# A change to a kernel

A Trainium2 kernel in raw Bass for eight cores. Each change is traced through the code before it is run; then its result is given, and at the end why.

## The inputs

From the reference program:

~~~python
D_MODEL = 2048
BATCH = 16
SEQ = 2048
DEPTH = 2
WIDTH_POOL = D_MODEL // 4
WIDTH_CONV = (3 * D_MODEL) // 8
WIDTH_SGU = D_MODEL - WIDTH_POOL - WIDTH_CONV
POOL_WINDOWS = (2, 4, 8, 16)
N_POOL_GROUPS = len(POOL_WINDOWS)
POOL_GROUP_DIM = WIDTH_POOL // N_POOL_GROUPS
CONV_WIDTH = 31
N_SGU_HEADS = 6
SGU_HEAD_DIM = WIDTH_SGU // N_SGU_HEADS
CHUNK = 128
D_FF = 4 * D_MODEL
IN_WIDTH = WIDTH_POOL + 2 * WIDTH_CONV + 2 * WIDTH_SGU
N_MOD = 6
LN_EPS = 1e-5
ALPHA = (2.0 * DEPTH) ** 0.25
BETA = (8.0 * DEPTH) ** -0.25
MOD_INIT = 0.5
kernel_name = 'hybrid_pool_conv_sgu_deepnorm_block'
def setup_inputs(seed: int = 0) -> dict:
    key = jax.random.key(seed)
    ks = jax.random.split(key, 24)
    f32 = jnp.float32
    nrm = lambda k, shape, s: jax.random.normal(k, shape, f32) * s
    L, D = DEPTH, D_MODEL
    return {
        'x': nrm(ks[0], (BATCH, SEQ, D), 1.0),
        'c': nrm(ks[1], (BATCH, D), 1.0),
        'w_mod': nrm(ks[2], (L, D, N_MOD * D), MOD_INIT * D ** -0.5),
        'b_mod': nrm(ks[3], (L, N_MOD * D), 0.02),
        'w_in': nrm(ks[4], (L, D, IN_WIDTH), D ** -0.5),
        'w_pool': nrm(ks[5], (L, N_POOL_GROUPS, POOL_GROUP_DIM, POOL_GROUP_DIM), POOL_GROUP_DIM ** -0.5),
        'ls_pool': 1.0 + nrm(ks[6], (L, WIDTH_POOL), 0.02),
        'conv_w': nrm(ks[7], (L, CONV_WIDTH, WIDTH_CONV), CONV_WIDTH ** -0.5),
        'conv_b': nrm(ks[8], (L, WIDTH_CONV), 0.02),
        'ln_conv_g': 1.0 + nrm(ks[9], (L, WIDTH_CONV), 0.02),
        'ln_conv_b': nrm(ks[10], (L, WIDTH_CONV), 0.02),
        'w_sgu': nrm(ks[11], (L, N_SGU_HEADS, CHUNK, CHUNK), CHUNK ** -0.5),
        'b_sgu': 1.0 + nrm(ks[12], (L, N_SGU_HEADS, CHUNK), 0.02),
        'ln_sgu_g': 1.0 + nrm(ks[13], (L, WIDTH_SGU), 0.02),
        'ln_sgu_b': nrm(ks[14], (L, WIDTH_SGU), 0.02),
        'w_out': nrm(ks[15], (L, D, D), BETA * D ** -0.5),
        'ln_mix_g': 1.0 + nrm(ks[16], (L, D), 0.02),
        'ln_mix_b': nrm(ks[17], (L, D), 0.02),
        'w_ff1': nrm(ks[18], (L, D, D_FF), D ** -0.5),
        'w_ff2': nrm(ks[19], (L, D_FF, D), BETA * D_FF ** -0.5),
        'ln_ff_g': 1.0 + nrm(ks[20], (L, D), 0.02),
        'ln_ff_b': nrm(ks[21], (L, D), 0.02),
    }
~~~

## The kernel

This version passes the check below. Parts that the changes do not touch are left out, as marked.

~~~python
import numpy as np
import concourse.bass as bass
import concourse.mybir as mybir
from concourse.bass_utils import run_bass_kernel_spmd
from contextlib import ExitStack
F32 = mybir.dt.float32
BF16 = mybir.dt.bfloat16
U8 = mybir.dt.uint8
I32 = mybir.dt.int32
AF = mybir.ActivationFunctionType
ALU = mybir.AluOpType
D = 2048
KC = 16
T = 512
L_ALL = 2
SEQ = 2048
UE = 4096
ZE = 4096
CE = 2560
KE = 2048
NCV = 12
PIECE = 2048
NPIECE = 8
SPARE = {"v": (8,), "c": (12,), "k": (16,), "f": (20, 24, 28, 32, 36, 40)}
ALPHA = (2.0 * L_ALL) ** 0.25
EPS = 1e-5
EPSM = EPS / (ALPHA * ALPHA)
NCORES = 8
NGC = 192
NMU = NGC // 2
U_A, U_GV, U_ZU, U_OUT, U_F1, U_F2 = 0, 2, 8, 11, 19, 51
NU = 83
NSU = 56
NPASS = 4
NHX = 4
COL = {1: 0, 2: 1, 5: 2, 6: 3, 7: 4, 3: 5, 4: 6}
PPN = (("lncg", 6), ("lncb", 6), ("lnsg", 6), ("lnsb", 6), ("ls", 4),
       ("lnmg", 16), ("lnmb", 16), ("lnfg", 16), ("lnfb", 16), ("cb", 48))
NPP = L_ALL * sum(n for _, n in PPN)
HALO = 4
HW = 64 + HALO
SHM, S1M, GMA, SHF, S1F, GFA = range(6)
NBANK = 6
SUMB, SQB = 6, 7
class Sem:
    def __init__(self, h):
        self.h, self.n = h, 0
class Events:
    def __init__(self, old):
        self.old, self.new = old, {}
    def up(self, sem, by, *names):
        sem.n += by
        for name in names:
            assert name not in self.new, name
            self.new[name] = (sem.h, sem.n)
        return sem.h, by
    def at(self, name):
        if self.old is None:
            return None
        return self.old[name]
class Engine:
    def __init__(self, e, ev):
        self.e, self.ev, self.seen = e, ev, {}
    def wait_ge(self, name):
        got = self.ev.at(name)
        if got is not None and self.seen.get(got[0].name, 0) < got[1]:
            self.e.wait_ge(got[0], got[1])
            self.seen[got[0].name] = got[1]
class Plan:
    def __init__(self, npair):
        self.npair = npair
        self.raw = []
        self.units = []
        self.begin, self.end = {}, {}
        self.rr = 0
        self.uses = [0] * NBANK
        self.turns = {}
        self.f = 0
        self.ln = 0
        self.held = {}
        self.windows, self.shut = [], {}
    def lend(self, part, *names):
        self.windows.append([part, len(self.raw), names, None, None])
    def take_back(self, part, key):
        w = [w for w in self.windows if w[0] == part][-1]
        w[3:] = [len(self.raw), key]
        self.shut.setdefault(key, [])
    def bank(self):
        i = self.rr % NBANK
        self.rr += 1
        self.uses[i] += 1
        return i, self.uses[i]
    def turn(self, buf, *names):
        was = self.turns.get(buf, ())
        self.turns[buf] = names
        return was
    def unit(self, kind, g, store=False):
        i = len(self.units)
        self.units.append((kind, g, store))
        self.begin.setdefault(len(self.raw), []).append(i)
        return i
    def done(self, i, *names):
        self.end.setdefault(len(self.raw), []).append((i, names))
    def add(self, *step):
        self.raw.append(step)
# ... lines 106 to 173 left out
    def __init__(self, items, s0, s1):
        self.items, self.s0, self.s1, self.done = items, s0, s1, 0
    def pump(self, i):
        want = len(self.items) * (i + 1 - self.s0) / float(self.s1 - self.s0)
        while self.done < len(self.items) and self.done < want:
            self.items[self.done]()
            self.done += 1
    def flush(self):
        while self.done < len(self.items):
            self.items[self.done]()
            self.done += 1
def make_plan(npair):
    P = Plan(npair)
    NP_ = L_ALL * npair
    def mod(u):
        i = P.unit("m", u)
        P.done(i, ("mod_pe", u))
        P.add("mod", u, i, P.bank())
    def stat(n, sub, b, oc, pos):
        si = pos % 2
        sqt = (si, P.turn(("sq", si), ("acq", n, sub, b, pos))) if pos > 0 else None
        prev = P.first.get(b)
        if pos == 0:
            P.first[b] = oc
        P.add("stat", n, sub, b, oc, pos, prev, sqt)
    P.first = {}
    def stats():
        i = P.ln
        P.ln += 1
        return i, P.turn("stat", ("ln_last", i)), P.turn(("t", 0), ("recip", i))
    def main_ln(n, sub, b, extra):
        idx = []
        def begin():
            idx.append(stats())
        items = [lambda: None, lambda: (begin(), P.add("sa", n, sub, b, idx[0])),
                 lambda: P.add("sb", idx[0], float(D), 1), lambda: None, lambda: P.add("sc", idx[0][0])]
        for kc in range(KC):
            items.append(lambda kc=kc: P.add("norm", n, sub, b, kc, idx[0][0]))
            if extra[kc] is not None:
                items.append(extra[kc])
        return items
    def ln_mix(n, b):
        return main_ln(n, 0, b, [lambda kc=kc: P.add("h", n, 1, b, kc) for kc in range(KC)])
    def ln_ff(n, b):
        extra = [None] * KC
        for q in range(4):
            extra[q * 4 + 3] = lambda q=q: P.add("park", n, b, q)
        return main_ln(n, 1, b, extra)
    def hstream(n):
        def ld(i):
            P.add("hld", n, i, P.turn(("hx", i % NHX), ("h", n, 0, i // KC, i % KC)))
        def use(i):
            P.add("huse", n, i)
            if i + NHX < 2 * KC:
                ld(i + NHX)
        return [lambda: [ld(i) for i in range(NHX)]] + [lambda i=i: use(i) for i in range(2 * KC)]
    def plain_ff(n):
        return n % npair == 0
    def pair(n):
# ... lines 233 to 235 left out
        ticks, att, bgs = [], {}, []
        def at(t, fn):
            att.setdefault(t, []).append(fn)
        def held(key, kind, g, begin):
            if begin:
                P.held[key] = P.unit(kind, g)
            return P.held[key]
        def gate(b, c):
            i = held("in", "w", l * NU + U_GV + c, b == 0)
            P.add("gate", n, b, c, i, P.bank(), P.turn(("ft", b), ("val", n, b, c)))
        def val(b, c):
            i = P.held["in"]
            if b == 1:
                P.done(i, ("val_pe", n, 1, c))
            P.add("val", n, b, c, i, P.bank(), P.turn(("hp", b), ("hs", n, b, c)))
        def cload(u):
            keep = 1 if l == 0 else 0
            P.add("cload", n, u, "cast" if p <= keep else "load", p == keep)
        def conv(u):
            P.add("conv", n, u, P.bank(), P.turn(("co", u % 2), ("cs", n, u)))
            if u + 2 < NCV:
                cload(u + 2)
        def csq(b, c):
            P.add("csq", n, b, c, P.turn(("hp", c % 2), ("cstat", n, b, c)))
        cln = {}
        def cstats(b, c):
            if c == 0:
                cln[b] = stats()
            P.add("cstat", n, b, c, cln[b])
        def conv_ln(b):
            def two(c):
                for k in (c, c + 1):
                    P.add("cnorm", n, b, k, cln[b][0], P.turn(("at", k % 2), ("silu", n, b, k)))
                for k in (c, c + 1):
                    P.add("silu", n, b, k)
            return [lambda: P.add("sb", cln[b], 768.0, 0), lambda: None, lambda: P.add("sc", cln[b][0])] + [
                lambda c=c: two(c) for c in range(0, 6, 2)]
        def pool(b, g):
            i = held("in", "w", l * NU + U_A + g // 2, g % 2 == 0 and b == 0)
            if g % 2 == 1 and b == 1:
                P.done(i, ("a_pe", n, b, g))
            P.add("a", n, b, g, i, P.bank(), P.turn(("at", b), ("pooled", n, b, g), ("ahalo", n, b, g)),
                  P.turn(("ft", 0), ("pooled", n, b, g)), P.turn(("ft", 1), ("pooled", n, b, g)))
        def zv(b, tb, i3):
            i = held("z", "z", l * 3 + i3, b == 0 and tb == 0)
            if b == 1 and tb == 3:
                P.done(i, ("zv_pe", n, b, tb, i3))
            P.add("zv", n, b, tb, i3, i, P.bank())
        def zu(b, h):
            i = held("in", "w", l * NU + U_ZU + h // 2, h % 2 == 0 and b == 0)
            if h % 2 == 1 and b == 1:
                P.done(i, ("zu_pe", n, b, h))
            P.add("zu", n, b, h, i, P.bank())
        def out(b, oc, begin, end):
            i = held("out", "w", l * NU + U_OUT + oc // 2, begin)
            if end:
                P.done(i, ("out_pe", n, b, oc))
            bank = P.bank()
            P.add("out", n, b, oc, i, bank)
            P.add("resid", n, 0, b, oc, bank, 0, True)
            stat(n, 0, b, oc, oc)
        def ff1(b, q, i, half, unit, names):
            j = half * 8 + i
            f = P.f % 2
            P.f += 1
            if names:
                P.done(unit, ("ff1_pe", n, q, b, j), *names[1:])
            P.add("ff1", n, q, b, j, half, unit, P.bank(), f, P.turn(("ft", f), ("f", n, q, b, j)))
        def ff2(b, q, i, half, unit, names):
            oc = half * 8 + i
            if names:
                P.done(unit, ("ff2_pe", n, q, b, oc), *names[1:])
            bank = P.bank()
            P.add("ff2", n, q, b, oc, half, unit, bank)
            P.add("resid", n, 1, b, oc, bank, q, q == NPASS - 1)
            if q == NPASS - 1:
                stat(n, 1, b, oc, 2 * i + half)
        def prep(su, unit):
            P.add("prep", l, su, unit, su % 2, P.turn(("st", su % 2), ("sstored", l, su)))
        def ff1_plain(q):
            def tick(i, b, half, begin, end):
                g = l * NU + U_F1 + q * 8 + i
                kind = "w" if q == 0 else "f"
                unit = held("ff", kind, g, begin)
                su = (q - 1) * 8 + i
                ff1(b, q, i, half, unit, end and ((0,) if q == 0 else (0, ("astored", l, su), ("prep", l, su))))
                if begin and q > 0:
                    prep(su, unit)
                if q == 0 and not plain and b == 1 and half == 1:
                    P.add("fcomb", n, q, i)
# ... lines 326 to 334 left out
        def ff2_plain(q):
            def tick(i, k):
                b, half = k % 2, k // 2
                g = l * NU + U_F2 + q * 8 + i
                su = 24 + q * 8 + i
                unit = held("ff", "f", g, k == 0)
                ff2(b, q, i, half, unit, (0, ("astored", l, su), ("prep", l, su)) if k == 3 else None)
                if k == 0:
                    prep(su, unit)
            for i in range(8):
                for k in range(4):
                    ticks.append(lambda i=i, k=k: tick(i, k))
        class Block:
            def __init__(self, typ, q, i):
                self.typ, self.q, self.i = typ, q, i
                self.su = (q - 1) * 8 + i if typ == 1 else 24 + q * 8 + i
                self.key = (n, typ, q, i)
# ... lines 352 to 383 left out
        def chain(blocks):
            order = []
            for k, blk in enumerate(blocks):
                order += [(blk, 2), (blk, 5)]
                if k:
                    order += [(blocks[k - 1], 7), (blocks[k - 1], 6)]
                order += [(blk, 1), (blk, 4), (blk, 3)]
            order += [(blocks[-1], 7), (blocks[-1], 6)]
            for blk, m in order:
                ticks.append(lambda blk=blk, m=m: blk.product(m))
# ... lines 394 to 414 left out
                        at(49 + 2 * tb + b, lambda b=b, tb=tb: P.add("zfin", n, b, tb))
        for h in range(6):
            for b in range(2):
                ticks.append(lambda b=b, h=h: zu(b, h))
                at(57 + 2 * h + b, lambda b=b, h=h: P.add(
                    "sgu", n, b, h, P.bank(), P.turn(("ft", b), ("sgu", n, b, h))))
        for c in range(6):
            at(36 + c, lambda c=c: csq(0, c))
            at(37 + c, lambda c=c: cstats(0, c))
            at(53 + c, lambda c=c: csq(1, c))
            at(54 + c, lambda c=c: cstats(1, c))
        assert len(ticks) == 68
        bgs.append(Bg(conv_ln(0), 43, 52))
        bgs.append(Bg(conv_ln(1), 60, 69))
        if n == 0:
            for oc in range(KC):
                for b in range(2):
                    ticks.append(lambda b=b, oc=oc: out(b, oc, oc % 2 == 0 and b == 0, oc % 2 == 1 and b == 1))
            at(99, lambda: [f() for f in ln_mix(n, 0)])
        else:
            for b in range(2):
                for oc in range(KC):
                    ticks.append(lambda b=b, oc=oc: out(b, oc, oc % 2 == 0, oc % 2 == 1))
# ... lines 438 to 495 left out
    P.nt = P.nr = 0
# ... lines 497 to 506 left out
        for kc in range(KC):
# ... lines 508 to 514 left out
def build_program(npair):
    P = make_plan(npair)
    steps = P.steps()
    old = None
    for _ in range(2):
        nc, old = emit(npair, P, steps, old)
    return nc
def emit(npair, P, steps, old):
    nc = bass.Bass("TRN2", target_bir_lowering=False, dynamic_dma_scratch_size=4096)
    ntile = 2 * npair
    def dram(name, shape, dt, kind):
        return nc.dram_tensor(name, shape, dt, kind=kind).ap()
# ... lines 527 to 543 left out
    ev = Events(old)
    es = ExitStack()
    with es:
        def sem(name):
            return Sem(es.enter_context(nc.semaphore(name)))
        pe, act, dve, pool, sp = (Engine(e, ev) for e in (nc.tensor, nc.scalar, nc.vector, nc.gpsimd, nc.sync))
        pe_done, act_done, dve_done, pool_done = (sem(f"{x}_done") for x in ("pe", "act", "dve", "pool"))
# ... lines 551 to 568 left out
        ARENA = 225088
        arena = es.enter_context(nc.sbuf_tensor("arena", [128, ARENA], U8))[:, :]
        psum = es.enter_context(nc.psum_tensor("ps", [128, 8 * 512], F32))[:, :]
        banks = [psum[:, i * 512:(i + 1) * 512] for i in range(8)]
        cur = [0]
        def alloc(nbytes):
            lo = (cur[0] + 63) // 64 * 64
            cur[0] = lo + nbytes
            assert cur[0] <= ARENA, cur[0]
            return lo
        def view(lo, dt, n):
            return arena[:, lo:lo + n * (4 if dt in (F32, I32) else 2)].bitcast(dt)
        XO = [alloc(32768) for _ in range(2)]
        HO = [alloc(16384) for _ in range(2)]
# ... lines 583 to 587 left out
        YO = [alloc(16384) for _ in range(2)]
        HGO = [alloc(48 * HW * 2) for _ in range(2)]
        assert HGO[1] - HGO[0] == 48 * HW * 2
        VGO = [alloc(1024) for _ in range(2)]
        ATO = [alloc(528 * 4) for _ in range(2)]
        HPO = [alloc(1024) for _ in range(2)]
        COO = [alloc(1024) for _ in range(2)]
        assert cur[0] <= end_f
        cur[0] = end_f
        VLO = [HX0, HX0 + 6144]
        WKO = HX0 + 13312
        RG = alloc(NPIECE * PIECE)
        sq = [view(alloc(2048), F32, 512) for _ in range(2)]
        ACO = alloc(8192)
        acc = [view(ACO, F32, 512), view(ACO + 4096, F32, 512)]
        acq = [view(ACO + 2048, F32, 512), view(ACO + 6144, F32, 512)]
        rbuf = [view(ACO + 2048 * i, F32, 512) for i in range(4)]
        CVO = [HX0 + 8192, ACO - 2048]
        tb_ = [view(alloc(2048), F32, 512) for _ in range(2)]
        tmpa = tb_[0]
        ft = [view(alloc(528 * 4), F32, 528) for _ in range(2)]
# ... lines 609 to 631 left out
        yT = [view(o, BF16, KC * T).rearrange("p (k t) -> p k t", t=T) for o in YO]
        fT = [view(F0 + b * 16384, BF16, KC * T).rearrange("p (k t) -> p k t", t=T) for b in range(2)]
        hX = [view(HX0 + m * 8192, BF16, 8 * T).rearrange("p (k t) -> p k t", t=T) for m in range(3)]
        fX = [view(FX0 + m * 8192, BF16, 8 * T).rearrange("p (k t) -> p k t", t=T) for m in range(3)]
        hx_in_buf = [view(HX0 + 16384 + i * 2048, F32, T) for i in range(NHX)]
        cvw = [view(o, BF16, CE) for o in CVO]
        sums = [view(FX0 + i * 10240, BF16, 5120).rearrange("p (m t) -> p m t", t=1024) for i in range(2)]
        hg = view(HGO[0], BF16, 2 * 48 * HW).rearrange("p (b g t) -> p b g t", b=2, t=HW)
        vln = [view(o, BF16, 4 * 768).rearrange("p (b f) -> p b f", f=768) for o in VLO]
        aT = [view(o, F32, 528) for o in ATO]
        hp = [view(o, BF16, 512) for o in HPO]
        co = [view(o, BF16, 512) for o in COO]
        ppo, o = {}, 0
        for nm, cnt in PPN:
            ppo[nm] = (o, cnt)
            o += L_ALL * cnt
        def ppv(nm, l, i0=0, cnt=1):
            o_, per = ppo[nm]
            return pp[:, o_ + l * per + i0:o_ + l * per + i0 + cnt]
        def dsc(m, l, kc, b):
            a = ((l * 6 + m) * 16 + kc) * 2 + b
            return der[:, a:a + 1]
        def mod_at(m, l, kc):
            return ("mod", l * 48 + m * 8 + kc // 2)
        def home(p):
            return RG + p * PIECE if p < NPIECE else HX0 + (p - 8) * PIECE if p < 20 else F0 + (p - 20) * PIECE
        def slot(i, dt, lo, cnt):
            return view(home(P.place[i][0]) + lo, dt, cnt)
        def cbuf(u):
            return u % 2
        def ff1_last(n):
            return ("ff1_pe", n, NPASS - 1, 1, 15) if n % npair == 0 else ("prod", 6, n, 1, NPASS - 1, 7)
        def ff2_last(n):
            return ("ff2_pe", n, NPASS - 1, 1, 15) if n % npair == 0 else ("prod", 6, n, 2, NPASS - 1, 7)
        def operand(m, plain, extra, k):
            if m in (1, 6, 7):
                return extra[(1, 6, 7).index(m)][:, k, :]
            return plain[{2: 0, 5: 1, 4: 0, 3: 1}[m]][:, k + (8 if m in (5, 4) else 0), :]
        def cell(what, i):
            return {"11": (0, i), "12": (1, i), "21": (0, i + 8), "22": (1, i + 8)}[what]
        def vg(b, tb, i3):
            return view((YO[b] + 10240 + tb * 1024, HGO[b] + tb * 1024, VGO[b])[i3], F32, 256)
        def x_rows(n, b):
            return (b * npair + n % npair) * 128
        def pe_program():
            e = pe.e
            def take(bank):
                if bank[1] > 1:
                    pe.wait_ge(("free", bank[0], bank[1] - 1))
                return banks[bank[0]]
            for s in steps:
# ... lines 683 to 729 left out
                elif k == "cstat":
# ... lines 731 to 737 left out
                    names = [("cstat", n, b, c)] + ([("stats", ln)] if c == 5 else [])
                    e.matmul(banks[SQB], lhsT=oneb, rhs=hp[c % 2], start=(c == 0), stop=(c == 5)).then_inc(
                        *ev.up(pe_done, 1, *names))
                elif k == "sa":
# ... lines 742 to 746 left out
                    pe.wait_ge(("acq", n, sub, b, KC - 1))
                    e.matmul(banks[SQB], lhsT=onef, rhs=acq[b], start=True, stop=True).then_inc(
                        *ev.up(pe_done, 1, ("stats", ln), ("sa", n, sub, b)))
                elif k == "pmm":
# ... lines 751 to 753 left out
                    pe.wait_ge(("pooled", n, b, g))
                    e.matmul(ps, lhsT=wpb[:, g, :], rhs=yT[b][:, g, :], start=True, stop=True).then_inc(
                        *ev.up(pe_done, 1, ("full", *bank), ("pmm_pe", n, b, g)))
                elif k == "zv":
# ... lines 758 to 775 left out
                elif k == "out":
                    _, n, b, oc, i, bank = s
                    ps = take(bank)
                    pe.wait_ge(("unit", i))
                    wv = slot(i, BF16, (oc % 2) * 4096, 2048)
                    for kc in range(KC):
                        if kc < 4:
                            pe.wait_ge(("ypool", n, b, kc))
                        elif kc < 10:
                            pe.wait_ge(("silu", n, b, kc - 4))
                        else:
                            pe.wait_ge(("sgu", n, b, kc - 10))
                        m = e.matmul(ps, lhsT=wv[:, kc * 128:kc * 128 + 128], rhs=yT[b][:, kc, :], start=(kc == 0),
                                     stop=(kc == KC - 1))
                    m.then_inc(*ev.up(pe_done, 1, ("full", *bank), ("out_pe", n, b, oc)))
                elif k == "ff1":
                    _, n, q, b, j, half, i, bank, _, _ = s
                    ps = take(bank)
                    pe.wait_ge(("unit", i))
# ... lines 795 to 810 left out
                elif k == "prod":
# ... lines 812 to 815 left out
                    else:
                        ps = banks[bank[0]]
                        if m == 4:
                            pe.wait_ge(("sb", *key))
                        elif m == 3:
                            pe.wait_ge(("g", *key))
# ... lines 822 to 843 left out
        def act_program():
            e = act.e
            def h_op(n, sub, b, kc, src):
                l = n // npair
                msc, msh = ((S1M, SHM), (S1F, SHF))[sub]
                act.wait_ge(mod_at(msc, l, kc))
                act.wait_ge(mod_at(msh, l, kc))
                if sub == 1:
                    act.wait_ge(("zu_pe", n, b, 5))
                elif n > 0:
                    act.wait_ge(ff1_last(n - 1))
                names = [("h", n, sub, b, kc)]
                e.activation(out=hT[b][:, kc, :], in_=src, func=AF.Identity, scale=dsc(msc, l, kc, b),
                             bias=dsc(msh, l, kc, b)).then_inc(*ev.up(act_done, 1, *names))
            for s in steps:
# ... lines 859 to 878 left out
                elif k == "gate":
                    _, n, b, c, i, bank, was = s
                    act.wait_ge(("full", *bank))
                    for w in was:
                        act.wait_ge(w)
                    e.activation(out=ft[b][:, 0:T], in_=banks[bank[0]], func=AF.Sigmoid).then_inc(
                        *ev.up(act_done, 1, ("gate", n, b, c), ("free", *bank)))
                elif k == "a":
# ... lines 887 to 890 left out
                    act.wait_ge(("athalo", n, b, g))
                    e.activation(out=aT[b][:, 16:528], in_=banks[bank[0]], func=AF.Copy).then_inc(
                        *ev.up(act_done, 1, ("a", n, b, g), ("free", *bank)))
                elif k == "pmm":
# ... lines 895 to 897 left out
                    e.activation(out=yT[b][:, g, :], in_=banks[bank[0]], func=AF.Identity,
                                 scale=ppv("ls", n // npair, g), bias=0.0).then_inc(
                        *ev.up(act_done, 1, ("ypool", n, b, g), ("free", *bank)))
                elif k == "csq":
                    _, n, b, c, was = s
                    act.wait_ge(("ycload", n, b, c))
                    for w in was:
                        act.wait_ge(w)
                    e.activation(out=hp[c % 2], in_=yT[b][:, 4 + c, :], func=AF.Square).then_inc(
                        *ev.up(act_done, 1, ("csq", n, b, c)))
                elif k == "sb":
                    _, (ln, _, twas), nf, ec = s
                    act.wait_ge(("stats", ln))
                    for w in twas:
                        act.wait_ge(w)
                    e.activation(out=tmpa, in_=banks[SUMB], func=AF.Square, scale=1.0 / nf).then_inc(
                        *ev.up(act_done, 1, ("musq", ln)))
                    act.wait_ge(("var", ln))
                    act.wait_ge("cst")
                    e.activation(out=tmpa, in_=tmpa, func=AF.Sqrt, bias=cst[:, ec:ec + 1], scale=1.0).then_inc(
                        *ev.up(act_done, 1, ("std", ln)))
                elif k == "silu":
                    _, n, b, c = s
                    l = n // npair
                    act.wait_ge(("cnorm", n, b, c))
                    e.activation(out=yT[b][:, 4 + c, :].rearrange("q (s p) -> q p s", p=8),
                                 in_=aT[c % 2][:, 0:T].rearrange("q (p s) -> q p s", s=64), func=AF.Silu,
                                 scale=ppv("lncg", l, c), bias=ppv("lncb", l, c)).then_inc(
                        *ev.up(act_done, 1, ("silu", n, b, c)))
                elif k == "norm":
                    _, n, sub, b, kc, ln = s
                    l = n // npair
                    gn, bn = (("lnmg", "lnmb"), ("lnfg", "lnfb"))[sub]
                    act.wait_ge(("norm", n, sub, b, kc))
                    act.wait_ge("consts_in")
                    e.activation(out=xT[b][:, kc, :], in_=xT[b][:, kc, :], func=AF.Identity, scale=ppv(gn, l, kc),
                                 bias=ppv(bn, l, kc)).then_inc(*ev.up(act_done, 1, ("aff", n, sub, b, kc)))
                elif k == "park":
                    _, n, b, q = s
# ... lines 937 to 942 left out
                elif k == "zv":
# ... lines 944 to 947 left out
                    if i3 == 2 and tb > 0:
                        act.wait_ge(("zfin", n, b, tb - 1))
                    e.activation(out=vg(b, tb, i3), in_=banks[bank[0]][:, 0:256], func=AF.Gelu).then_inc(
                        *ev.up(act_done, 1, ("zv", n, b, tb, i3), ("free", *bank)))
                elif k == "zfin":
                    _, n, b, tb = s
                    sm = small[b * 4 + tb]
                    act.wait_ge(("vshift", n, b, tb))
                    act.wait_ge(("conv_pe", n, NCV - 2))
                    for w in P.shut[("vln", n)]:
                        act.wait_ge(w)
                    if n in (1, npair):
                        act.wait_ge(("ckept", n // npair, NCV - 2))
                    for i3 in range(3):
                        act.wait_ge(("zv", n, b, tb, i3))
                        names = [("zfin", n, b, tb)] if i3 == 2 else []
                        e.activation(out=vln[b][:, tb, i3 * 256:(i3 + 1) * 256], in_=vg(b, tb, i3), func=AF.Identity,
                                     scale=sm[:, 21:22], bias=sm[:, 22:23]).then_inc(*ev.up(act_done, 1, *names))
                elif k == "zu":
                    _, n, b, h, i, bank = s
                    act.wait_ge(("full", *bank))
                    act.wait_ge(("zfin", n, b, min(h, 3)))
                    e.activation(out=yT[b][:, 10 + h, :], in_=banks[bank[0]], func=AF.Gelu).then_inc(
                        *ev.up(act_done, 1, ("zu", n, b, h), ("free", *bank)))
                elif k == "stat":
                    _, n, sub, b, oc, pos, prev, sqt = s
                    act.wait_ge(("xf", n, sub, b, oc))
                    if pos == 0:
                        if n > 0 or sub > 0:
                            act.wait_ge(("sa", n, 0, b) if sub else ("sa", n - 1, 1, b))
                        e.activation(out=acq[b], in_=xT[b][:, oc, :], func=AF.Square).then_inc(
                            *ev.up(act_done, 1, ("sq", n, sub, b, 0)))
                    else:
                        for w in sqt[1]:
                            act.wait_ge(w)
                        e.activation(out=sq[sqt[0]], in_=xT[b][:, oc, :], func=AF.Square).then_inc(
                            *ev.up(act_done, 1, ("sq", n, sub, b, pos)))
                elif k == "ff1":
                    _, n, q, b, j, half, i, bank, f, was = s
                    act.wait_ge(("full", *bank))
                    for w in was:
                        act.wait_ge(w)
                    e.activation(out=ft[f][:, 0:T], in_=banks[bank[0]], func=AF.Square).then_inc(
                        *ev.up(act_done, 1, ("f_sq", n, q, b, j)))
                elif k == "e_sb":
                    _, key, bank, t, was = s
                    act.wait_ge(("prod", 2, *key))
                    for w in was:
                        act.wait_ge(w)
                    e.activation(out=tb_[t], in_=banks[bank[0]], func=AF.Copy).then_inc(
                        *ev.up(act_done, 1, ("sb", *key)))
                elif k == "e1":
                    _, what, key, bank, t, r, was = s
                    b, j = cell(what, key[3])
                    if what in ("21", "12"):
                        act.wait_ge(("prod", 4 if what == "21" else 3, *key))
                        for w in was:
                            act.wait_ge(w)
                        e.activation(out=rbuf[r], in_=banks[bank[0]], func=AF.Relu).then_inc(
                            *ev.up(act_done, 1, ("read", what, *key)))
                        act.wait_ge(("read", what, *key))
                    else:
                        act.wait_ge(("sum", what, *key))
                        e.activation(out=rbuf[r], in_=rbuf[r], func=AF.Relu).then_inc(
                            *ev.up(act_done, 1, ("relu", what, *key)))
                        act.wait_ge(("relu", what, *key))
                    e.activation(out=fT[b][:, j, :], in_=rbuf[r], func=AF.Square).then_inc(
                        *ev.up(act_done, 1, ("f1", what, *key)))
            for q in range(8):
                act.wait_ge(("park", L_ALL * npair - 1, q // 4, q % 4))
        def dve_program():
            e = dve.e
            def ins(i, *names):
                i.then_inc(*ev.up(dve_done, 1, *names))
            for s in steps:
# ... lines 1023 to 1061 left out
                elif k == "mod":
# ... lines 1063 to 1068 left out
                    e.scalar_tensor_tensor(
                        out=der[:, a:a + 4].rearrange("p (c b) -> p c b", b=2),
                        in0=banks[bank[0]][:, 0:4].rearrange("p (c b) -> p c b", b=2), scalar=sc,
                        in1=bmd[:, 2 * u:2 * u + 2].unsqueeze(2).to_broadcast([128, 2, 2]),
                        op0=ALU.mult, op1=ALU.add).then_inc(*ev.up(dve_done, 1, ("mod", u), ("free", *bank)))
                elif k == "val":
                    _, n, b, c, i, bank, was = s
                    dve.wait_ge(("full", *bank))
                    dve.wait_ge(("gate", n, b, c))
                    for w in was:
                        dve.wait_ge(w)
                    e.tensor_tensor(out=hp[b].rearrange("q (p s) -> q s p", s=64),
                                    in0=banks[bank[0]].rearrange("q (s p) -> q s p", p=8),
                                    in1=ft[b][:, 0:T].rearrange("q (s p) -> q s p", p=8), op=ALU.mult).then_inc(
                        *ev.up(dve_done, 1, ("val", n, b, c), ("free", *bank)))
                elif k == "conv":
                    _, n, u, bank, was = s
                    dve.wait_ge(("full", *bank))
                    for w in was:
                        dve.wait_ge(w)
                    e.tensor_tensor(out=co[u % 2].rearrange("q (g t) -> q g t", t=128),
                                    in0=banks[bank[0]].rearrange("q (g t) -> q g t", t=128),
                                    in1=ppv("cb", n // npair, u * 4, 4).unsqueeze(2).to_broadcast([128, 4, 128]),
                                    op=ALU.add).then_inc(*ev.up(dve_done, 1, ("conv", n, u), ("free", *bank)))
                elif k == "sb":
                    _, (ln, _, _), nf, ec = s
                    dve.wait_ge(("stats", ln))
                    dve.wait_ge(("musq", ln))
                    e.scalar_tensor_tensor(out=tmpa, in0=banks[SQB], scalar=1.0 / nf, in1=tmpa, op0=ALU.mult,
                                           op1=ALU.subtract).then_inc(*ev.up(dve_done, 1, ("var", ln)))
                elif k == "sc":
                    _, ln = s
                    dve.wait_ge(("std", ln))
                    e.reciprocal(out=banks[SQB], in_=tmpa).then_inc(*ev.up(dve_done, 1, ("recip", ln)))
                elif k == "cnorm":
                    _, n, b, c, ln, was = s
                    f = c % 2
                    for w in was:
                        dve.wait_ge(w)
                    e.scalar_tensor_tensor(out=aT[f][:, 0:T], in0=banks[SUMB], scalar=-1.0 / 768.0,
                                           in1=yT[b][:, 4 + c, :], op0=ALU.mult, op1=ALU.add).then_inc(
                        *ev.up(dve_done, 1, ("cmean", n, b, c)))
                    dve.wait_ge(("recip", ln))
                    dve.wait_ge(("cmean", n, b, c))
                    names = [("cnorm", n, b, c)] + ([("ln_last", ln)] if c == 5 else [])
                    e.tensor_tensor(out=aT[f][:, 0:T], in0=banks[SQB], in1=aT[f][:, 0:T], op=ALU.mult).then_inc(
                        *ev.up(dve_done, 1, *names))
                elif k == "a":
                    _, n, b, g, i, bank, _, was0, was1 = s
                    for w in was0 + was1:
                        dve.wait_ge(w)
                    dve.wait_ge(("a", n, b, g))
                    w, c, i2, src = 2 << g, 1, 0, aT[b]
                    while c < w:
                        dst = ft[i2 % 2]
# ... lines 1124 to 1131 left out
                    e.scalar_tensor_tensor(out=yT[b][:, g, :], in0=src[:, 16:528], scalar=1.0 / w,
                                           in1=aT[b][:, 16:528], op0=ALU.mult, op1=ALU.subtract).then_inc(
                        *ev.up(dve_done, 1, *names))
                    if edge:
                        dve.wait_ge("invc")
                        e.tensor_tensor(out=sm2, in0=src[:, 16:32], in1=invc[:, g * 16:(g + 1) * 16],
                                        op=ALU.mult).then_inc(*ev.up(dve_done, 1, ("pedge", n, b, g)))
                        dve.wait_ge(("pedge", n, b, g))
                        e.tensor_tensor(out=yT[b][:, g, 0:16], in0=sm2, in1=aT[b][:, 16:32],
# ... lines 1141 to 1153 left out
                elif k == "zfin":
# ... lines 1155 to 1157 left out
                    e.tensor_scalar(out=sm[:, 22:23], in0=sm[:, 18:19], scalar1=sm[:, 21:22], scalar2=-1.0,
                                    op0=ALU.mult, op1=ALU.mult).then_inc(*ev.up(dve_done, 1, ("vshift", n, b, tb)))
                elif k == "sgu":
                    _, n, b, h, bank, was = s
# ... lines 1162 to 1347 left out
        def pool_program():
            e = pool.e
            for s in steps:
# ... lines 1351 to 1358 left out
                elif k == "consts":
# ... lines 1360 to 1362 left out
                    e.affine_select(out=w3, in_=w3, pattern=[[0, 6], [1, 128]], compare_op=ALU.is_ge, fill=0.0,
                                    base=0, channel_multiplier=-1).then_inc(*ev.up(pool_done, 1, ("wsm", n)))
                    pool.wait_ge(("wsm", n))
                    e.tensor_copy(out=wmt.rearrange("p a t -> p (a t)"), in_=wsm).then_inc(
                        *ev.up(pool_done, 1, ("wmt", n)))
                    e.tensor_copy(out=wpb.rearrange("p a t -> p (a t)"), in_=wpf).then_inc(
                        *ev.up(pool_done, 1, ("wpb", n)))
                elif k == "hghalo":
                    _, n = s
                    for w in P.shut.get(("hg", n), ()):
                        pool.wait_ge(w)
                    if n > 0:
                        pool.wait_ge(ff2_last(n - 1))
                        if (n - 1) % npair == 0:
                            pool.wait_ge(("sstored", (n - 1) // npair, NSU - 1))
                            pool.wait_ge(("sstored", (n - 1) // npair, NSU - 2))
                        if n % npair:
                            pool.wait_ge(("hgsave", n - 1))
                    for b in range(2):
                        if n % npair == 0:
                            m = e.memset(hg[:, b, :, 0:HALO], 0.0)
                        else:
                            m = e.tensor_copy(out=hg[:, b, :, 0:HALO], in_=hhalo[:, b])
                        m.then_inc(*ev.up(pool_done, 1, ("hghalo", n, b)))
                elif k == "hgsave":
                    _, n = s
                    pool.wait_ge(("hghalo", n, 1))
                    for b in range(2):
                        for c in range(6):
                            pool.wait_ge(("hgload", n, b, c))
                        names = [("hgsave", n)] if b == 1 else []
                        e.tensor_copy(out=hhalo[:, b], in_=hg[:, b, :, HW - HALO:HW]).then_inc(
                            *ev.up(pool_done, 1, *names))
                elif k == "a":
                    _, n, b, g, i, bank, was, _, _ = s
                    for w in was:
                        pool.wait_ge(w)
                    if n % npair == 0:
                        m = e.memset(aT[b][:, 0:16], 0.0)
                    else:
                        pool.wait_ge(("ahalo", n - 1, b, g))
                        m = e.tensor_copy(out=aT[b][:, 0:16], in_=ahalo[:, b, g])
                    m.then_inc(*ev.up(pool_done, 1, ("athalo", n, b, g)))
                    pool.wait_ge(("a", n, b, g))
                    e.tensor_copy(out=ahalo[:, b, g], in_=aT[b][:, 512:528]).then_inc(
                        *ev.up(pool_done, 1, ("ahalo", n, b, g)))
                elif k == "zv":
                    _, n, b, tb, i3, i, bank = s
                    if i3 == 2:
                        sm = small[b * 4 + tb]
                        pool.wait_ge("cst")
                        pool.wait_ge(("vvar", n, b, tb))
                        e.tensor_tensor(out=sm[:, 21:22], in0=sm[:, 20:21], in1=cst[:, 2:3], op=ALU.pow).then_inc(
                            *ev.up(pool_done, 1, ("vrstd", n, b, tb)))
                elif k == "stat":
                    _, n, sub, b, oc, pos, prev, sqt = s
                    if pos > 0:
                        if pos == 1 and (n > 0 or sub > 0):
                            pool.wait_ge(("sa", n, 0, b) if sub else ("sa", n - 1, 1, b))
                        if pos > 1:
                            pool.wait_ge(("acc", n, sub, b, pos - 1))
                        pool.wait_ge(("xf", n, sub, b, oc))
                        e.tensor_tensor(out=acc[b], in0=xT[b][:, prev, :] if pos == 1 else acc[b],
                                        in1=xT[b][:, oc, :], op=ALU.add).then_inc(
                            *ev.up(pool_done, 1, ("acc", n, sub, b, pos)))
                        pool.wait_ge(("sq", n, sub, b, pos))
                        if pos > 1:
                            pool.wait_ge(("acq", n, sub, b, pos - 1))
                        e.tensor_tensor(out=acq[b], in0=acq[b], in1=sq[sqt[0]], op=ALU.add).then_inc(
                            *ev.up(pool_done, 1, ("acq", n, sub, b, pos)))
# ... lines 1433 to 1541 left out
def _chunk_a(W, col):
    return W[:, col:col + 128].reshape(16, 128, 128).transpose(1, 0, 2).reshape(128, 2048)
# ... lines 1544 to 1585 left out
    def pch(a, n):
        return f(a).reshape(L_ALL, n, 128).transpose(2, 0, 1).reshape(128, -1)
# ... lines 1588 to 1597 left out
def _tile(x):
    B, S_, D_ = x.shape
    return np.ascontiguousarray(x.reshape(B, S_ // T, T, KC, 128).transpose(0, 1, 4, 3, 2).reshape(-1, KC * T))
def _untile(y, S_):
    return y.reshape(-1, S_ // T, 128, KC, T).transpose(0, 1, 4, 3, 2).reshape(-1, S_, D)
def _maps(inputs, ncores):
    x = np.asarray(inputs["x"], dtype=np.float32)
    sh, cT = _prep_shared(inputs)
    maps = []
    for r in range(ncores):
        m = dict(sh)
        m["x"] = _tile(x[2 * r:2 * r + 2])
        m["c2"] = np.ascontiguousarray(cT[:, :, 2 * r:2 * r + 2].reshape(128, 32))
        maps.append(m)
    return maps
def kernel(**inputs):
    B, S_, D_ = inputs["x"].shape
    maps = _maps(inputs, NCORES)
    nc = build_program(S_ // T)
    res = run_bass_kernel_spmd(nc, maps, core_ids=list(range(NCORES)))
    return np.concatenate([_untile(np.asarray(res.results[r]["y"], dtype=np.float32), S_)
                           for r in range(NCORES)], axis=0)
~~~

## The check

Each version is built for the chip and then run in the instruction-level simulator with its race detector on. The run must end, and the outputs must be finite and agree with the reference within bounds. A version can fail by a data race, a semaphore race, a deadlock, NaN or inf, wrong values, a read of memory that it has not written, or a refusal by the build. The simulator fills memory that was never written with NaN and refuses most reads of bytes that still belong to an earlier tile.

## Change 1, to the kernel above

~~~diff
--- before.py
+++ after.py
@@ -263,13 +263,16 @@
                 cln[b] = stats()
             P.add("cstat", n, b, c, cln[b])
         def conv_ln(b):
-            def two(c):
-                for k in (c, c + 1):
-                    P.add("cnorm", n, b, k, cln[b][0], P.turn(("at", k % 2), ("silu", n, b, k)))
-                for k in (c, c + 1):
+            def three(c):
+                for k in range(c, c + 3):
+                    P.add("cnorm", n, b, k, cln[b][0], P.turn(("at" if k < 2 else "cn", k), ("sperm", n, b, k)))
+            def silu(c):
+                for k in range(c, c + 3):
                     P.add("silu", n, b, k)
-            return [lambda: P.add("sb", cln[b], 768.0, 0), lambda: None, lambda: P.add("sc", cln[b][0])] + [
-                lambda c=c: two(c) for c in range(0, 6, 2)]
+            return [lambda: P.add("sb", cln[b], 768.0, 0), lambda: None, lambda: P.add("sc", cln[b][0]),
+                    lambda: three(0), lambda: three(3), lambda: silu(0)] + [
+                lambda k=k: P.add("sperm", n, b, k) for k in range(3)] + [lambda: silu(3)] + [
+                lambda k=k: P.add("sperm", n, b, k) for k in range(3, 6)]
         def pool(b, g):
             i = held("in", "w", l * NU + U_A + g // 2, g % 2 == 0 and b == 0)
             if g % 2 == 1 and b == 1:
@@ -421,11 +424,11 @@
         for c in range(6):
             at(36 + c, lambda c=c: csq(0, c))
             at(37 + c, lambda c=c: cstats(0, c))
-            at(53 + c, lambda c=c: csq(1, c))
+            at(51 + c, lambda c=c: csq(1, c))
             at(54 + c, lambda c=c: cstats(1, c))
         assert len(ticks) == 68
-        bgs.append(Bg(conv_ln(0), 43, 52))
-        bgs.append(Bg(conv_ln(1), 60, 69))
+        bgs.append(Bg(conv_ln(0), 43, 55))
+        bgs.append(Bg(conv_ln(1), 60, 68))
         if n == 0:
             for oc in range(KC):
                 for b in range(2):
@@ -639,6 +642,7 @@
         hg = view(HGO[0], BF16, 2 * 48 * HW).rearrange("p (b g t) -> p b g t", b=2, t=HW)
         vln = [view(o, BF16, 4 * 768).rearrange("p (b f) -> p b f", f=768) for o in VLO]
         aT = [view(o, F32, 528) for o in ATO]
+        cnb = [aT[0][:, 0:T], aT[1][:, 0:T]] + rbuf
         hp = [view(o, BF16, 512) for o in HPO]
         co = [view(o, BF16, 512) for o in COO]
         ppo, o = {}, 0
@@ -782,7 +786,7 @@
                         if kc < 4:
                             pe.wait_ge(("ypool", n, b, kc))
                         elif kc < 10:
-                            pe.wait_ge(("silu", n, b, kc - 4))
+                            pe.wait_ge(("sperm", n, b, kc - 4))
                         else:
                             pe.wait_ge(("sgu", n, b, kc - 10))
                         m = e.matmul(ps, lhsT=wv[:, kc * 128:kc * 128 + 128], rhs=yT[b][:, kc, :], start=(kc == 0),
@@ -920,10 +924,8 @@
                     _, n, b, c = s
                     l = n // npair
                     act.wait_ge(("cnorm", n, b, c))
-                    e.activation(out=yT[b][:, 4 + c, :].rearrange("q (s p) -> q p s", p=8),
-                                 in_=aT[c % 2][:, 0:T].rearrange("q (p s) -> q p s", s=64), func=AF.Silu,
-                                 scale=ppv("lncg", l, c), bias=ppv("lncb", l, c)).then_inc(
-                        *ev.up(act_done, 1, ("silu", n, b, c)))
+                    e.activation(out=cnb[c], in_=cnb[c], func=AF.Silu, scale=ppv("lncg", l, c),
+                                 bias=ppv("lncb", l, c)).then_inc(*ev.up(act_done, 1, ("silu", n, b, c)))
                 elif k == "norm":
                     _, n, sub, b, kc, ln = s
                     l = n // npair
@@ -973,6 +975,8 @@
                     _, n, sub, b, oc, pos, prev, sqt = s
                     act.wait_ge(("xf", n, sub, b, oc))
                     if pos == 0:
+                        if sub == 0:
+                            act.wait_ge(("sperm", n, 1, 5))
                         if n > 0 or sub > 0:
                             act.wait_ge(("sa", n, 0, b) if sub else ("sa", n - 1, 1, b))
                         e.activation(out=acq[b], in_=xT[b][:, oc, :], func=AF.Square).then_inc(
@@ -1075,12 +1079,8 @@
                     _, n, b, c, i, bank, was = s
                     dve.wait_ge(("full", *bank))
                     dve.wait_ge(("gate", n, b, c))
-                    for w in was:
-                        dve.wait_ge(w)
-                    e.tensor_tensor(out=hp[b].rearrange("q (p s) -> q s p", s=64),
-                                    in0=banks[bank[0]].rearrange("q (s p) -> q s p", p=8),
-                                    in1=ft[b][:, 0:T].rearrange("q (s p) -> q s p", p=8), op=ALU.mult).then_inc(
-                        *ev.up(dve_done, 1, ("val", n, b, c), ("free", *bank)))
+                    e.tensor_tensor(out=ft[b][:, 0:T], in0=banks[bank[0]], in1=ft[b][:, 0:T], op=ALU.mult).then_inc(
+                        *ev.up(dve_done, 1, ("gated", n, b, c), ("free", *bank)))
                 elif k == "conv":
                     _, n, u, bank, was = s
                     dve.wait_ge(("full", *bank))
@@ -1102,16 +1102,17 @@
                     e.reciprocal(out=banks[SQB], in_=tmpa).then_inc(*ev.up(dve_done, 1, ("recip", ln)))
                 elif k == "cnorm":
                     _, n, b, c, ln, was = s
-                    f = c % 2
                     for w in was:
                         dve.wait_ge(w)
-                    e.scalar_tensor_tensor(out=aT[f][:, 0:T], in0=banks[SUMB], scalar=-1.0 / 768.0,
+                    if n in (1, npair):
+                        dve.wait_ge(("ckept", n // npair, NCV - 1))
+                    e.scalar_tensor_tensor(out=cnb[c], in0=banks[SUMB], scalar=-1.0 / 768.0,
                                            in1=yT[b][:, 4 + c, :], op0=ALU.mult, op1=ALU.add).then_inc(
                         *ev.up(dve_done, 1, ("cmean", n, b, c)))
                     dve.wait_ge(("recip", ln))
                     dve.wait_ge(("cmean", n, b, c))
                     names = [("cnorm", n, b, c)] + ([("ln_last", ln)] if c == 5 else [])
-                    e.tensor_tensor(out=aT[f][:, 0:T], in0=banks[SQB], in1=aT[f][:, 0:T], op=ALU.mult).then_inc(
+                    e.tensor_tensor(out=cnb[c], in0=banks[SQB], in1=cnb[c], op=ALU.mult).then_inc(
                         *ev.up(dve_done, 1, *names))
                 elif k == "a":
                     _, n, b, g, i, bank, _, was0, was1 = s
@@ -1406,6 +1407,20 @@
                     pool.wait_ge(("a", n, b, g))
                     e.tensor_copy(out=ahalo[:, b, g], in_=aT[b][:, 512:528]).then_inc(
                         *ev.up(pool_done, 1, ("ahalo", n, b, g)))
+                elif k == "val":
+                    _, n, b, c, i, bank, was = s
+                    pool.wait_ge(("gated", n, b, c))
+                    for w in was:
+                        pool.wait_ge(w)
+                    e.tensor_copy(out=hp[b].rearrange("q (p s) -> q p s", s=64),
+                                  in_=ft[b][:, 0:T].rearrange("q (s p) -> q p s", p=8)).then_inc(
+                        *ev.up(pool_done, 1, ("val", n, b, c)))
+                elif k == "sperm":
+                    _, n, b, c = s
+                    pool.wait_ge(("silu", n, b, c))
+                    e.tensor_copy(out=yT[b][:, 4 + c, :].rearrange("q (s p) -> q s p", p=8),
+                                  in_=cnb[c].rearrange("q (p s) -> q s p", s=64)).then_inc(
+                        *ev.up(pool_done, 1, ("sperm", n, b, c)))
                 elif k == "zv":
                     _, n, b, tb, i3, i, bank = s
                     if i3 == 2:
@@ -1419,6 +1434,8 @@
                     if pos > 0:
                         if pos == 1 and (n > 0 or sub > 0):
                             pool.wait_ge(("sa", n, 0, b) if sub else ("sa", n - 1, 1, b))
+                        if pos == 1 and sub == 0:
+                            pool.wait_ge(("sperm", n, 1, 5))
                         if pos > 1:
                             pool.wait_ge(("acc", n, sub, b, pos - 1))
                         pool.wait_ge(("xf", n, sub, b, oc))
~~~

### Trace

1. Hunks in order.
   - `conv_ln`: two triples of `cnorm`, two `silu` triples and six `sperm` steps. Turn keys are ("at",0), ("at",1), ("cn",2..5).
   - Schedule: `csq(1,c)` moves from 53+c to 51+c. The Bg spans become 43–55 and 60–68.
   - `cnb`: aT[0], aT[1], rbuf[0..3], with no new allocation.
   - PE `out` waits `sperm` instead of `silu`.
   - ACT `silu` works in place in `cnb[c]`.
   - ACT `stat` pos 0 and Pool `stat` pos 1, sub 0, gain a wait on ("sperm",n,1,5).
   - DVE `val` becomes an in-place product in `ft[b]`, named "gated"; the hp wait leaves it.
   - DVE `cnorm` writes `cnb[c]` and waits ("ckept",l,11) for n in (1, npair).
   - Pool gains `val` (ft to hp) and `sperm` (cnb to yT).

2. Do the permutations agree? The old silu read "(p s) -> q p s" and wrote "(s p) -> q p s", so element p*64+s went to s*8+p. `sperm` reads "(p s) -> q s p" with s=64 and writes "(s p) -> q s p" with p=8, which is the same map. The old `val` put s*8+p of the product at p*64+s. The Pool copy reads ft as "(s p) -> q p s" and writes hp as "(p s) -> q p s", again the same map. Both views have 512 elements, and fp32 becomes bf16 on the copy. Values agree.

3. Operand legality: Pool reads ft and cnb and writes hp and yT, all SBUF. The Trainium skill (PSUM page) bars GpSimd from PSUM, and no bank is named in either Pool step. The DVE product has one PSUM input. Closed.

4. Is ft or hp reused too soon? Gate claims ("ft",b) under ("val",n,b,c), now incremented by Pool after its read, so the next gate waits for that copy. "gated" frees the bank once DVE has read it. Pool waits "gated" and then the hp `was` (the hs store, or cstat of the previous pair). DVE `a` waits was0+was1, which carry the val name, before it overwrites ft. Every removed wait reappears on the engine that now writes hp.

5. The `cnb` bytes: rbuf[0..3] sit at ACO, +2048, +4096, +6144, the bytes of acc[0], acq[0], acc[1], acq[1]. cvw[1] starts at ACO-2048 and is 5120 bytes, to ACO+3072, so it overlaps rbuf[0] and half of rbuf[1]. Can `cnorm` overwrite weights still needed? DVE `sb` waits ("stats",ln), carried by cstat(n,0,5). That follows csq(n,0,5), whose ycload of channel block 5 needs conv units 10 and 11, so their PE reads are over. The copy-out to DRAM happens at `p == keep`: n=1 in layer 0, n=npair in layer 1, exactly the two values guarded by `ckept` 11. The printed `zfin` waits unit 10 of the same family. Closed as far as printed; conv_load is left out.

6. Earlier users of acc/acq: sa(n-1,1,b) reads them on PE. cstat(n,0,0) claims "stat" from the preceding LN, whose `ln_last` follows its `sa`. Both sa steps come first on PE if ln_ff(n-1) is placed before tick 37. The placing lines are left out; the single SUMB/SQB pair and the turn chain support that order. The e1 readers of rbuf finish before the last ff2 statistics.

7. Later users: sub-0 stat pos 0 writes acq[b] on ACT after sperm(n,1,5); pos 1 writes acc[b] on Pool after the same name. Is one name enough for cnb 2..5? It stands for a pool_done count reached after all earlier Pool increments, so sperm 2..4 are included. The Pool self-wait also respects the skill's GPSIMD warning that consecutive Pool instructions are no barrier between cores. For b=1, cnorm(1,k) waits sperm(0,k) through the turn. The next pair's Pool `a` waits sperm(n,1,0/1) through ("at",b).

8. Trips of `conv_ln(0)`: 13 items over 12 ticks. At i=43 want is 1.08, so items 0 and 1; at i=47 want is 5.42, so item 5 (silu 0..2) is added; at i=54 want is 13, so all are. `conv_ln(1)`: 13 items over 8 ticks, at i=67 want is 13. All sperm steps therefore precede `out` at tick 68 and its stat. cstat(1,0) at tick 54 needs `ln_last` from three(3), added by tick 46. Closed.

9. The csq shift creates forward waits. csq(1,0)@51 takes hp[0] and csq(1,1)@52 takes hp[1]. csq(1,2)@53 then waits cstat(1,0), which PE meets at 54. Does PE need ACT past csq@53 to get there? PE at 54 runs a zv product; six banks rotate, so its bank was freed by the ACT gelu near tick 48. cstat(1,0) needs csq(1,0)@51 and `ln_last`, both earlier. PE passes.
   - csq(1,4)@55 waits cstat(1,2)@56, needing csq(1,2) and a zu product with an old bank.
   - csq(1,5)@56 waits cstat(1,3)@57. sgu(0,0) is ahead of it on PE and needs vln[0], finished by zfin(0,3)@55; zfin(1,3)@56 was registered before the csq loop anyway.
   
   No cycle closes.

10. vrstd(0,3) at tick 54 can queue behind sperm(0,3) and sperm(0,4), which wait silu(3) added at tick 51. That lies before csq@53 on ACT and needs only DVE cnorm. So zfin progresses. Pool `val` waits gated, which DVE raises in the same step, and the hp `was`, from earlier steps. Pool's DMA steps are left out, so their position relative to `val` cannot be checked.

11. In-place and same-engine hazards: `cmean` is followed by a DVE wait on ("cmean"), then the product signals "cnorm", then ACT silu waits it, then Pool waits silu. sperm overwrites yT[b][:,4+c] only after cnorm, its last reader, and after the stats. PE `out` waits sperm for kc 4..9, so it cannot read unpermuted data. out_pe then covers every aT and rbuf read before the region is reused.

12. Forecast: no fault follows from the printed lines. The riskiest new access is `cnorm` writing rbuf over acc/acq/cvw[1]; it is closed before by stats and ckept 11, and after by the sperm(n,1,5) waits. The remainder is hidden aliasing or placement around ACO. The version is expected to pass.

Verdict before the run: it passes the check (chance of passing: 77 in 100).

### Result

The version passed the check. It also gave the right result on a Trainium2 chip.

## Why change 1 passed

A near version failed with a data race:

~~~text
RaceCondition: Single-core race (core 0)
WRITE(arena) without proper synchronization with prior op READ(arena) which is Pool instruction #413, but this WRITE is only synchronized with Pool instructions through #407.
Prior Instruction I-82363 :  PL TensorCopy out=[dt.bfloat16@arena_set+72704:[[112544, 128], [1, 512]]] in=[dt.float32@arena_set+50176:[[56272, 128], [1, 64], [64, 8]]]  update:S[pool_done]++1
Current Instruction I-82377 :  PL TensorTensor out=[dt.float32@arena_set+50176:[[56272, 128], [1, 512]]] in=[dt.float32@arena_set:[[56272, 128], [1, 512]], dt.float32@arena_set+512:[[56272, 128], [1, 512]]] op=AluOpType.add  update:S[pool_done]++1
~~~

From that version to this one:

~~~diff
--- before.py
+++ after.py
@@ -1435,4 +1435,6 @@
                         if pos == 1 and (n > 0 or sub > 0):
                             pool.wait_ge(("sa", n, 0, b) if sub else ("sa", n - 1, 1, b))
+                        if pos == 1 and sub == 0:
+                            pool.wait_ge(("sperm", n, 1, 5))
                         if pos > 1:
                             pool.wait_ge(("acc", n, sub, b, pos - 1))
~~~

The riskiest place is Pool's first sum of the mixer statistics. `cnb` puts `cnb[2]` on `rbuf[0]`, at `ACO`, the bytes of `acc[0]`. Pool's `sperm` for c=2 reads them; the `pos == 1` sum for b=0 overwrites them.

For b=0, `xf` likely reaches Pool through the PE `out` product, but that product waits only on `("sperm", n, 0, kc - 4)`. For n > 0 all b=0 products come first, so nothing there covers `sperm` for b=1; at n=0 the products alternate, and a b=1 product that waits on it precedes this one on PE. The new `pool.wait_ge(("sperm", n, 1, 5))` does: `pool_done` counts up, so reaching that count includes the earlier `sperm(n,1,2)`.

The near version lacks just this wait. Its message names a Pool TensorCopy reading fp32 at 50176 (byte 200704) as #413, and a Pool add writing 50176 from 0 and 512. Those inputs are `xT[0]` chunks 0 and 1, so this is `acc[0]`, synchronized only through #407. The read is `sperm(n,1,2)`: its output starts at byte 145408, while `YO` to `COO` take 56192 bytes below `RG` at 180224, so `yT[0]` ends by 140416 and the output lies in `yT[1]`.

The rule: a Pool write needs a wait or an explicit drain after an earlier Pool read of the same bytes, and queue order is not enough for the detector. Both operands start at partition 0, so each core meets only its own partitions. No chip run of the near version is shown. `acq[0]` is guarded separately by the ACT wait at `pos == 0`.

The trace in hindsight. The forecast was right, and step 7 decided it: the sub-0 writes to `acc` and `acq` follow `sperm(n,1,5)`, and one count covers the earlier copies.

Step 11 is false: "out_pe then covers every aT and rbuf read before the region is reused". For n > 0 the b=0 `out` products come first and wait only on `sperm(n,0,*)`, while `acc[0]` reuses `rbuf[0]`, which `sperm(n,1,2)` still reads; the near version raced there.

Steps 6, 9 and 10 rest partly on left-out lines: the placing of `ln_ff`, the `zv` order and the tick of vrstd. Step 5 leans on conv_load. Step 12's doubt about aliasing around `ACO`, and step 10's about Pool order, are settled for these runs by the simulator pass and, separately, the right result on the chip.

To carry over. When scratch is aliased onto another stage's accumulators, check for each half of the buffer that the first writer waits, by semaphore, on the last reader of both batches, even when reader and writer are both on Pool.
